# A change to a kernel

A Trainium2 kernel in raw Bass. Each change is traced through the code before it is run; then its result is given, and at the end why.

## The inputs

From the reference program:

~~~python
D_MODEL = 1024
BATCH = 1
SEQ = 512
DEPTH = 1
HEAD_DIM = 64
ATTN_GROUPS = ((128, 1), (512, 4), (2048, 16))
N_GROUPS = len(ATTN_GROUPS)
ATTN_HEADS_PER_GROUP = 4
ATTN_GROUP_WIDTH = ATTN_HEADS_PER_GROUP * HEAD_DIM
Q_BLOCK = 128
ROPE_THETA = 10000.0
RWKV_HEADS = 8
RWKV_WIDTH = RWKV_HEADS * HEAD_DIM
DECAY_LORA = 32
ICLR_LORA = 32
GATE_LORA = 96
RWKV_GN_EPS = 64e-5
D_FF = 4 * D_MODEL
PLE_DIM = 256
NORM_EPS = 1e-6
ATTN_QKV_COLS = 3 * N_GROUPS * ATTN_GROUP_WIDTH
RWKV_SPLITS = (RWKV_WIDTH, 2 * RWKV_WIDTH, 3 * RWKV_WIDTH,
               3 * RWKV_WIDTH + DECAY_LORA, 3 * RWKV_WIDTH + DECAY_LORA + ICLR_LORA)
RWKV_COLS = 3 * RWKV_WIDTH + DECAY_LORA + ICLR_LORA + GATE_LORA
GATE_COLS = 2 * D_MODEL
IN_COLS = ATTN_QKV_COLS + RWKV_COLS + GATE_COLS
N_HEADS = 8
HEAD_DIM_2 = D_MODEL // (2 * N_HEADS)
V_DIM = 2 * HEAD_DIM_2
ATT_QK_WIDTH = N_HEADS * 2 * HEAD_DIM_2
ATT_V_WIDTH = N_HEADS * V_DIM
ROPE_DIM = HEAD_DIM_2 // 4
ROPE_THETA_2 = 500000.0
def setup_inputs(seed=0):
    out = dict(first_inputs(seed))
    for name, value in second_inputs(seed + 1).items():
        if name != "x":
            out[name + "_2"] = value
    return out
def setup_inputs(seed=0):
    import zlib
    import numpy as np
    out = dict(_drawn_inputs(seed))
    spreads = {}
    factors = {'rwkv_k_k': 6.808,
     'rwkv_k_a': 3.651,
     'rwkv_ln_w': 4.302,
     'rwkv_ln_b': 4.075,
     'mix_post_norm': 4.126,
     'ffn_pre_norm': 4.496,
     'ffn_post_norm': 4.948,
     'ple_post_norm': 5.343,
     'norm_attn_g_2': 7.651,
     'lam_q1_2': 8.0,
     'lam_k1_2': 8.0,
     'lam_q2_2': 7.937,
     'lam_k2_2': 5.943,
     'subln_g_2': 8.0,
     'norm_mlp_g_2': 4.869,
     'final_norm_g_2': 2.877}
    for name, (base, spread) in spreads.items():
        noise = np.random.default_rng([zlib.crc32(name.encode()), seed]).standard_normal(out[name].shape)
        drawn = base * np.exp(spread * noise) if base else spread * noise
        out[name] = __import__('jax').numpy.asarray(drawn.astype(out[name].dtype))
    for name, factor in factors.items():
        out[name] = (out[name] * factor).astype(out[name].dtype)
    return out
~~~

## The kernel

This version passes the check below. Parts that the changes do not touch are left out, as marked.

~~~python
from contextlib import ExitStack, contextmanager
import numpy as np
import concourse.bass as bass
from concourse import mybir
F32 = mybir.dt.float32
F32R = mybir.dt.float32r
I32 = mybir.dt.int32
ALU = mybir.AluOpType
ACT = mybir.ActivationFunctionType
P = 128
T = 512
D = 1024
KT = D // P
NT = T // P
HD = 64
DFF = 4 * D
EPS = 1e-6
GN_EPS = 64e-5
NEG = -1.0e30
N_QKV = 18
N_RWKV = 14
U_QKV = 0
U_LORA = U_QKV + N_QKV
U_RKV = U_LORA + 2
U_GATE = U_LORA + N_RWKV
U_UP = U_GATE + 2 * KT
U_OUT = U_UP + KT
U_FFN = U_OUT + KT
U_PLE = U_FFN + 64
U_HEADS = U_PLE + KT
U_STEP = U_HEADS + 3
U_GATE2 = U_STEP + 32
N_EARLY = 6
U_OUT2 = U_GATE2 + 2 * KT - N_EARLY
U_FFN2 = U_OUT2 + KT
N_UNITS = U_FFN2 + 64
RING = 4
START_CLOCK = 24
MERGE_ORDER = (3, 0, 4, 1, 5, 2, 6, 7)
O_QKV = 0
O_RWKV = O_QKV + N_QKV
O_GATE = O_RWKV + N_RWKV
O_OUT = O_GATE + 2 * KT
O_FFN = O_OUT + KT
O_PLE = O_FFN + 48
O_HEADS = O_PLE + KT
O_GATE2 = O_HEADS + 3 + 31
O_OUT2 = O_GATE2 + 2 * KT - N_EARLY
O_FFN2 = O_OUT2 + KT
POOL_SPLIT_STEPS = (6, 10, 14, 18)
POOLW_STEP = 19
def step_unit(i):
    n, qt = i // 4, i % 4
    if n == 7:
        kind = ("gate", 2 + qt)
    elif qt < 3:
        kind = ("head", 3 * (n + 1) + qt)
    elif n < 4:
        kind = ("pool", n)
    else:
        kind = ("pool_weights", 0) if n == 4 else ("gate", n - 5)
    return kind, O_HEADS + 3 + i - (i > POOLW_STEP)
FILL_AHEAD = 28
FILL = {"turned": 2, "lower": 6, "mv": 1, "wu": 1, "chunks": 6, "states": 6, "mean": 2, "var": 1}
def gates_done(hp, place):
    names = list(FILL)
    before = sum(FILL[n] for n in names[:names.index(place) + 1])
    return min((FILL_AHEAD + sum(FILL.values()) * hp + before) // KT, 2 * KT)
POST_NORMS = (1, 3, 4, 7)
ADDED = (0, 1, 3, 4, 6, 7)
INPUTS = (0, 2, None, 5, 6)
PARAM_COLS = {}
def _columns():
    at = 0
    for name, n in (("mix_pre", 8), ("mix_post", 8), ("ffn_pre", 8), ("ffn_post", 8), ("ple_post", 8),
                    ("attn2", 8), ("mlp2", 8), ("final", 8), ("pool_scale", 8), ("mu", 14), ("w0", 4),
                    ("a0", 4), ("k_k", 4), ("k_a", 4), ("r_k", 4), ("ln_w", 4), ("ln_b", 4), ("subln", 1)):
        PARAM_COLS[name] = at
        at += n
    return at
N_PARAMS = _columns()
MATS = ("ident", "ones", "head_ones", "head_mean")
SCAN_MASKS = ("pair_lower", "pair_upper", "before", "upto", "lvl1", "lvl2", "lvl3", "lvl4", "lvl5")
LAM_INIT = 0.8 - 0.6 * float(np.exp(-0.0))
def shape_constants():
    i = np.arange(P)
    m = {"ident": np.eye(P), "ones": np.ones((P, P))}
    same_head = (i[:, None] // HD == i[None, :] // HD).astype(float)
    m["head_ones"], m["head_mean"] = same_head, same_head / HD
    r1, r2 = np.zeros((P, P)), np.zeros((P, P))
    for b in (0, 64):
        for j in range(32):
            r1[b + j, b + j + 32], r1[b + j + 32, b + j] = -1, 1
        for j in range(8):
            r2[b + j, b + j + 8], r2[b + j + 8, b + j] = -1, 1
    m["rot1"], m["rot2"] = r1.T, r2.T
    row, col = i[:, None], i[None, :]
    m["pair_lower"] = ((row == col + 1) & (col % 2 == 0)).astype(float)
    m["pair_upper"] = m["pair_lower"].T
    chunk = row // 64 == col // 64
    m["before"] = (chunk & (row < col)).astype(float)
    m["upto"] = (chunk & (row <= col)).astype(float)
    for l in range(1, 6):
        b = 2 ** l
        m[f"lvl{l}"] = ((row // (2 * b) == col // (2 * b)) & (row // b % 2 == 1) & (col // b % 2 == 0)).astype(float)
    mats = np.concatenate([m[n] for n in MATS], 1)
    scan_masks = np.concatenate([m[n] for n in SCAN_MASKS], 1)
    q = 4 * i[:, None]
    key = np.arange(T)[None, :]
    by4 = np.where(col <= row, 0.0, NEG)
    by16 = np.where((col <= row) & (col % 4 == row % 4), 0.0, NEG)
    masks = []
    for r in range(4):
        d = q + r - key
        masks += [np.where((d >= 0) & (d <= 128), 0.0, NEG), by4, by16]
    causal = np.where(key <= i[:, None] + 384, 0.0, NEG)
    f = i % HD
    inv1 = (10000.0 ** (-np.arange(0, HD, 2, dtype=np.float32) / np.float32(HD))).astype(np.float32)
    ang = (np.arange(T, dtype=np.float32)[None, :] * inv1[f % 32][:, None]).astype(np.float32).astype(np.float64)
    table1 = np.concatenate([np.cos(ang), np.sin(ang)], 1)
    inv2 = (500000.0 ** (-np.arange(0, 16, 2, dtype=np.float32) / np.float32(16))).astype(np.float32)
    invf2 = np.where(f < 16, inv2[f % 8], 0.0)
    small = np.zeros((P, 68))
    small[:, 0], small[:, 1], small[:, 2] = invf2, EPS, GN_EPS
    for g, w in enumerate((2, 4, 8, 16)):
        small[:, 4 + 16 * g:20 + 16 * g] = 1.0 / np.minimum(np.arange(16) + 1, w)
    c = np.ascontiguousarray
    f32 = np.float32
    return {"mats": c(mats, f32), "scan_masks": c(scan_masks, f32), "masks1": c(np.concatenate(masks, 1), f32),
            "causal": c(causal, f32), "table1": c(table1, f32), "rot1": c(m["rot1"], f32), "rot2": c(m["rot2"], f32), "small": c(small, f32)}
class Lane:
    def __init__(self, eng, sem, name):
        self.eng, self.sem, self.eng_name = eng, sem, name
        self.count, self.turn, self.each = {}, None, {}
    def value(self, name):
        n = self.count[name]
        return n + self.turn * self.each[name] if self.turn is not None else n
    def do(self, instruction, name="chain"):
        name = f"{self.eng_name}_{name}" if name == "chain" else name
        self.count[name] = self.count.get(name, 0) + 1
        instruction.then_inc(self.sem(name), 1)
        self.eng.wait_ge(self.sem(name), self.value(name))
    def ahead(self, instruction, name):
        self.count[name] = self.count.get(name, 0) + 1
        instruction.then_inc(self.sem(name), 1)
    def leaves(self, o):
        name = f"out_evicted{o % 2}"
        self.count[name] = o // 2
        return name
    @contextmanager
    def loop(self, turns, each):
        each = {(f"{self.eng_name}_chain" if k == "chain" else k): v for k, v in each.items()}
        before = dict(self.count)
        with self.eng.Fori(0, turns, 1) as g:
            self.turn, self.each = g, each
            yield g
        self.turn = None
        for k in [k for k in each if not k.startswith("out_evicted")]:
            assert self.count[k] - before.get(k, 0) == each[k], (k, self.count[k], before.get(k), each[k])
            self.count[k] += each[k] * (turns - 1)
def build(nc, a):
    ctx = ExitStack()
    with ctx:
        sems = {}
        def S(name):
            if name not in sems:
                sems[name] = ctx.enter_context(nc.semaphore(name))
            return sems[name]
        def sbuf(stack, name, shape, dt=F32):
            return stack.enter_context(nc.sbuf_tensor(name, shape, dt))
        h = sbuf(ctx, "h", [P, KT, T])
        raw = [sbuf(ctx, f"raw{i}", [P, KT, P]) for i in range(RING)]
        WH = [sbuf(ctx, f"w_high{i}", [P, KT, P], F32R) for i in range(RING)]
        WL = [sbuf(ctx, f"w_low{i}", [P, KT, P], F32R) for i in range(RING)]
        UH = sbuf(ctx, "u_high", [P, KT, T], F32R)
        UL = sbuf(ctx, "u_low", [P, KT, T], F32R)
        par = sbuf(ctx, "params", [P, N_PARAMS])
        mats = sbuf(ctx, "mats", [P, len(MATS) * P])
        small = sbuf(ctx, "small", [P, 68])
        rstd = sbuf(ctx, "rstd", [P, T])
        acc = sbuf(ctx, "acc", [P, T])
        roots = sbuf(ctx, "roots", [P, 2 * NT])
        sq = sbuf(ctx, "sq", [P, T])
        tmp = [sbuf(ctx, f"tmp{i}", [P, T]) for i in range(2)]
        PS = ctx.enter_context(nc.psum_tensor("PS", [P, 8, 512], F32))
        M = {n: mats[:, i * P:(i + 1) * P] for i, n in enumerate(MATS)}
        def col(name, j=0):
            return par[:, PARAM_COLS[name] + j:PARAM_COLS[name] + j + 1]
        def over(m, n=NT):
            return m.unsqueeze(1).to_broadcast([P, n, P])
        def flat(x):
            return x.rearrange("p a b -> p (a b)")
        def blk(x):
            return x.rearrange("p (a b) -> p a b", b=P)
        mix = ExitStack()
        OH = sbuf(mix, "o_high", [P, 2, T], F32R)
        OL = sbuf(mix, "o_low", [P, 2, T], F32R)
        att = ExitStack()
        aq = sbuf(att, "qk1", [P, 12, T])
        av = sbuf(att, "v1", [P, NT, 3, 256])
        table1 = sbuf(att, "table1", [P, 2 * T])
        rot1 = sbuf(att, "rotation1", [P, P])
        masks1 = sbuf(att, "masks1", [P, 4 * 768])
        sp1 = [sbuf(att, f"probs1_{i}", [P, 768]) for i in range(2)]
        pt1 = [sbuf(att, f"probsT1_{i}", [P, 768]) for i in range(2)]
        oA = sbuf(att, "o1", [P, 2, T])
        st = sbuf(att, "stats1", [P, 8])
        rt = sbuf(att, "rope_tmp", [P, T])
        zs = [sbuf(att, f"z_out{i}", [P, T]) for i in range(2)]
        att.close()
        YH = sbuf(mix, "y_high", [P, 4, T], F32R)
        YL = sbuf(mix, "y_low", [P, 4, T], F32R)
        rw = ExitStack()
        smask = sbuf(rw, "scan_masks", [P, len(SCAN_MASKS) * P])
        K_ = {n: smask[:, i * P:(i + 1) * P] for i, n in enumerate(SCAN_MASKS)}
        lora_w = sbuf(rw, "lora_w", [P, 512])
        lora_g = sbuf(rw, "lora_g", [P, 512])
        zp = [sbuf(rw, f"z_padded{i}", [P, T + 1]) for i in range(3)]
        la = sbuf(rw, "lora_in", [P, T])
        lg = sbuf(rw, "lora_gate", [P, T])
        G = sbuf(rw, "transitions", [P, 6, P])
        H = sbuf(rw, "chunk_inputs", [P, 7, P])
        St = sbuf(rw, "states", [P, 6, P])
        vs = sbuf(rw, "v_feature", [P, T])
        gt = sbuf(rw, "gate_feature", [P, T])
        PP = sbuf(rw, "decay_product", [P, 8, 65])
        FR, FA, FB, FK = (sbuf(rw, n, [P, T]) for n in ("r_scaled", "a_scaled", "b_scaled", "k_scaled"))
        bonus = acc
        RHS = sbuf(rw, "a_and_mv", [P, 2, NT, P])
        Bt, Kt, Vt = (sbuf(rw, n, [P, NT, P]) for n in ("b_token", "k_token", "v_token"))
        Lt, X, Y, Z = (sbuf(rw, n, [P, 2, T]) for n in ("lower_T", "inverse", "inverse_T", "product"))
        gs = [sbuf(rw, f"gate_out{i}", [P, T]) for i in range(2)]
        omka = sbuf(rw, "one_minus_ka", [P, 4])
        restart = sbuf(rw, "restart", [P, 8, 64])
        ends = sbuf(rw, "chunk_decay", [P, 8])
        scrap = sbuf(rw, "scrap", [P, 2])
        next_bonus = flat(St[:, 0:4, :])
        next_gate = flat(H[:, 0:4, :])
        rs, ks = Lt[:, 0, :], Lt[:, 1, :]
        wsum, aa = X[:, 0, :], X[:, 1, :]
        kk, ip = Y[:, 0, :], Y[:, 1, :]
        rw.close()
        late = ExitStack()
        ple = late.enter_context(nc.sbuf_tensor("ple", [P, KT, T], F32, side="right"))
        PH = sbuf(mix, "p_high", [P, 2, T], F32R)
        PL = sbuf(mix, "p_low", [P, 2, T], F32R)
        pf = sbuf(mix, "p_in", [P, 2, T])
        mg = ExitStack()
        MH = sbuf(mg, "merged_high", [P, KT, T], F32R)
        ML = sbuf(mg, "merged_low", [P, KT, T], F32R)
        gin = [sbuf(mg, f"gate_in{i}", [P, T]) for i in range(4)]
        mg.close()
        mix.close()
        ff = ExitStack()
        t8 = sbuf(ff, "branch_out", [P, KT, T])
        FH = sbuf(ff, "hidden_high", [P, 16, T], F32R)
        FL = sbuf(ff, "hidden_low", [P, 16, T], F32R)
        ff.close()
        late.close()
        b2 = ExitStack()
        aT = sbuf(b2, "attn_out2", [P, KT, T])
        poolT = sbuf(b2, "pool_out2", [P, KT, T])
        b2w = ExitStack()
        rot2 = sbuf(b2w, "rotation2", [P, P])
# ... lines 265 to 278 left out
        DH = sbuf(b2p, "pool_high", [P, 4, T], F32R)
        DL = sbuf(b2p, "pool_low", [P, 4, T], F32R)
# ... lines 281 to 290 left out
        def late_gates(m):
            return (tmp[0][:], tmp[1][:]) if m % 2 else (sq[:], acc[:])
        z_dram = nc.dram_tensor("z_spill", (N_RWKV, P, T), F32, kind="Internal").ap()
        gate_dram = nc.dram_tensor("gate_spill", (2 * KT, P, T), F32, kind="Internal").ap()
        def half_columns(x, l, half):
            return x.rearrange("p (q h b) -> p q h b", h=2, b=2 ** l)[:, :, half, :]
        def evicted(o):
            return S(f"out_evicted{o % 2}"), o // 2 + 1
# ... lines 299 to 318 left out
            def split(s, arrived, free):
                pool.wait_ge(S(f"raw_in{s}"), arrived)
                if free is not None:
                    pool.wait_ge(S("units_done"), free)
                    pool.sem_inc(S("slot_taken"), 1)
                lane.do(nc.gpsimd.tensor_scalar(flat(WH[s][:]), flat(raw[s][:]), 1.0, 0.0, ALU.mult, ALU.add),
                        "split_high")
                nc.gpsimd.tensor_tensor(flat(WL[s][:]), flat(raw[s][:]), flat(WH[s][:]).bitcast(F32),
                                        ALU.subtract).then_inc(S("split_done"), 1)
# ... lines 328 to 353 left out
        def _(pe):
            def mm(out, lhsT, rhs, start=True, stop=True):
                return nc.tensor.matmul(out, lhsT, rhs, start=start, stop=stop)
            def product(out, s, slices, high, low, wait_slice=None, start=True, stop=True, after_slice=None):
                for n, (k, r) in enumerate(slices):
                    if wait_slice is not None:
                        wait_slice(r)
                    first, last = start and n == 0, stop and n == len(slices) - 1
                    mm(out, WH[s][:, k, :], high[:, r, :], first, False)
                    mm(out, WH[s][:, k, :], low[:, r, :], False, False)
                    i = mm(out, WL[s][:, k, :], high[:, r, :], False, last)
                    if after_slice is not None and n < len(slices) - 1:
                        after_slice(r)
                return i
            ALL = [(k, k) for k in range(KT)]
            def unit(u, o, high, low, wait_slice=None, after_slice=None):
                pe.wait_ge(S("split_done"), u + 1)
                if u == U_STEP + POOLW_STEP + 1:
                    pe.wait_ge(S("pool_copied"), KT)
                if o >= 2:
                    pe.wait_ge(*evicted(o - 2))
                product(PS[:, o % 2, :], u % RING, ALL, high, low, wait_slice, after_slice=after_slice)\
                    .then_inc(S("units_done"), 1)
            class Filler:
                def __init__(self, u, o, n):
                    self.u, self.o, self.left, self.k = u, o, n * KT, 0
                def slices(self, n):
                    for _ in range(min(n, self.left)):
                        if self.k == 0:
                            pe.wait_ge(S("split_done"), self.u + 1)
                            pe.wait_ge(*evicted(self.o - 2))
                        x = product(PS[:, self.o % 2, :], self.u % RING, [(self.k, self.k)], UH, UL,
                                    start=self.k == 0, stop=self.k == KT - 1)
                        self.k, self.left = self.k + 1, self.left - 1
                        if self.k == KT:
                            x.then_inc(S("units_done"), 1)
                            self.k, self.u, self.o = 0, self.u + 1, self.o + 1
            def units_loop(u, o, n, high, low):
                with pe.Fori(0, n // 4, 1) as g:
                    for j in range(4):
                        pe.wait_ge(S("split_done"), g * 4 + (u + j + 1))
                        pe.wait_ge(S(f"out_evicted{(o + j) % 2}"), g * 2 + (o + j) // 2)
                        product(PS[:, (o + j) % 2, :], (u + j) % RING, ALL, high, low)\
                            .then_inc(S("units_done"), 1)
            def sum_tokens(squares, first, last):
                for t in range(NT):
                    x = mm(PS[:, 4 + t, 0:1], squares[:, t * P:(t + 1) * P], M["ones"][:, 0:1], first, last)
                return x
            def keep_clock(n):
                for _ in range(n):
                    mm(PS[:, 2, 0:P], M["ones"], M["ones"])
            def spread(n):
                pe.wait_ge(S("diag_ready"), n + 1)
                mm(PS[:, 3, :], M["ones"], acc[:]).then_inc(S("rms_spread"), 1)
            def post_norm(n):
                keep_clock(10)
                pe.wait_ge(S("squares_summed"), KT * (ADDED.index(n) + 1))
                sum_tokens(acc[:], True, True).then_inc(S("norm_summed"), 1)
                keep_clock(6)
                spread(n)
                if n != 7:
                    keep_clock(18)
            def first_units(u, o, n, squares):
                def add_squares(k):
                    pe.wait_ge(S("squared"), KT * n + k + 1)
                    x = sum_tokens(squares[:, k, :], k == 0, k == KT - 1)
                    if k == KT - 1:
                        x.then_inc(S("norm_summed"), 1)
# ... lines 422 to 429 left out
            def input_split(n):
                return lambda k: pe.wait_ge(S("u_low"), KT * n + k + 1)
# ... lines 432 to 470 left out
            def turn_probs(i):
                pe.wait_ge(S("probs"), i + 1)
                if i >= 1:
                    pe.wait_ge(S("probs_copied"), i)
                for j in range(6):
                    x = nc.tensor.transpose(PS[:, 4 + j // 4, (j % 4) * P:(j % 4 + 1) * P],
                                            sp1[i % 2][:, j * P:(j + 1) * P], M["ident"])
                x.then_inc(S("probs_turned"), 1)
            def values(i):
                r, n = i // 4, i % 4
                row = 64 * (n % 2)
                pe.wait_ge(S("probs_copied"), i + 1)
                if i >= 2:
                    pe.wait_ge(S("o_copied"), i - 1)
                out = PS[row:row + 64, 6 + i % 2, 0:P]
                for j in range(6):
                    g, t = (0, j) if j < 4 else (j - 3, r)
                    x = mm(out, av[:, t, g, n * 64:(n + 1) * 64], pt1[i % 2][:, j * P:(j + 1) * P],
                           j == 0, j == 5)
                x.then_inc(S("o_done"), 1)
# ... lines 491 to 502 left out
            def lora(bank, w, x, rows, hp):
                mm(PS[:, bank, :], w[rows, hp * P:(hp + 1) * P], x[rows, :]).then_inc(S("lora_done"), 1)
            def key_norm(hp):
                pe.wait_ge(S("k_squared"), hp + 1)
                mm(PS[:, 2, :], M["head_ones"], sq[:]).then_inc(S("k_summed"), 1)
            def bonus_and_gate(hp):
                pe.wait_ge(S("rk_ready"), hp + 1)
                mm(PS[:, 6, :], M["head_ones"], tmp[1][:]).then_inc(S("rk_summed"), 1)
                lora(7, lora_g, lg, slice(0, 96), hp)
# ... lines 512 to 521 left out
            for hp in range(4):
                for n, (src, bank) in enumerate(((FA, 2), (FB, 3), (vs, 5), (FK, 4))):
# ... lines 524 to 530 left out
                    for t in range(NT):
                        x = nc.tensor.transpose(PS[:, bank, t * P:(t + 1) * P], src[:, t * P:(t + 1) * P], M["ident"])
                    x.then_inc(S("turned"), 1)
                gates.slices(FILL["turned"])
                def tokens(banks, lhsT, rhs, signal):
                    for t in range(NT):
                        b = slice(t * P, (t + 1) * P)
                        for e in range(2):
                            r = slice(64 * e, 64 * e + 64)
                            x = mm(PS[:, banks[e], b], lhsT[r, b], rhs[r, b])
                            if signal and t == NT - 1:
                                x.then_inc(S(signal), 1)
# ... lines 543 to 546 left out
                tokens((3, 5), FB, FA, "upper_done")
                gates.slices(FILL["lower"])
                pe.wait_ge(S("bonus_ready"), hp + 1)
                pe.wait_ge(S("lora_used"), 3 * hp + 3)
# ... lines 551 to 568 left out
                for e in range(2):
# ... lines 570 to 573 left out
                    x.then_inc(S("mv_done"), 1)
                gates.slices(FILL["mv"])
                for e in range(2):
                    pe.wait_ge(S("mv_copied"), 2 * hp + e + 1)
# ... lines 578 to 580 left out
                    x.then_inc(S("wu_done"), 1)
                gates.slices(FILL["wu"])
                if hp < 3:
                    key_norm(hp + 1)
                WU = Z[:].rearrange("p w (t n) -> p w t n", t=NT)
# ... lines 586 to 597 left out
                def parts(ch):
                    r, t = slice(64 * (ch % 2), 64 * (ch % 2) + 64), ch // 2
                    return r, t, slice(t * P, (t + 1) * P)
# ... lines 601 to 609 left out
                x.then_inc(S("chunks_done"), 1)
                gates.slices(FILL["chunks"])
                pe.wait_ge(S("chunks_ready"), 9 * (hp + 1))
                pe.wait_ge(S("q_ready"), hp + 1)
                pe.wait_ge(S("y0_ready"), hp + 1)
                for ch in range(1, 7):
# ... lines 616 to 619 left out
                    if hp < 3 and ch == 1:
                        lora(4, lora_w, la, slice(0, 32), hp + 1)
                        lora(5, lora_w, la, slice(32, 64), hp + 1)
                    gates.slices(FILL["states"] // 6)
                pe.wait_ge(S("state_ready"), 6 * hp + 6)
                for ch in range(1, 8):
# ... lines 626 to 632 left out
                mm(PS[:, 5, :], M["head_mean"], FK[:]).then_inc(S("mean_done"), 1)
                gates.slices(FILL["mean"])
                pe.wait_ge(S("y_squared"), hp + 1)
                mm(PS[:, 4, :], M["head_mean"], sq[:]).then_inc(S("var_done"), 1)
                gates.slices(FILL["var"])
            def attention_and_embedding(m):
                u, b = U_UP + m, 2 + 3 * (m % 2)
                pe.wait_ge(S("split_done"), u + 1)
                product(PS[:, b + 2, :], u % RING, [(6, 0), (7, 1)], PH, PL)
                product(PS[:, b, :], u % RING, [(0, 0), (1, 1)], OH, OL)
# ... lines 643 to 686 left out
            def after_heads(c, o):
                pe.wait_ge(*evicted(o))
                if c >= 1:
                    pe.wait_ge(S("head_input"), c)
                src = tmp[o % 2]
                if c % 3 < 2:
                    x = mm(PS[:, 2, :], rot2[:], src[:])
                else:
                    for t in range(NT):
                        x = nc.tensor.transpose(PS[:, 2, t * P:(t + 1) * P], src[:, t * P:(t + 1) * P], M["ident"])
                x.then_inc(S("head_turned"), 1)
            def scores2(i):
                n, qt = i // 4, i % 4
                if qt == 0:
                    pe.wait_ge(S("head_input"), 3 * n + 3)
                if i >= 1:
                    pe.wait_ge(S("masked2"), 2 * i)
                for c in range(2):
                    r = slice(64 * c, 64 * c + 64)
                    x = mm(PS[:, 4 + c, 0:P * (qt + 1)], q2[n % 2][r, qt * P:(qt + 1) * P],
                           k2[n % 2][r, 0:P * (qt + 1)])
                x.then_inc(S("scores2"), 1)
            def turn_weights(i):
                qt = i % 4
                pe.wait_ge(S("weights2"), i + 1)
                if i >= 1:
                    pe.wait_ge(S("weights_copied"), i)
                for j in range(qt + 1):
                    x = nc.tensor.transpose(PS[:, 3, j * P:(j + 1) * P], e2[i % 2][:, 0, j * P:(j + 1) * P], M["ident"])
                x.then_inc(S("weights_turned"), 1)
            def values2(i):
                n, qt = i // 4, i % 4
                pe.wait_ge(S("weights_copied"), i + 1)
                if qt == 0 and n >= 1:
                    pe.wait_ge(S("a_copied"), n)
                for j in range(qt + 1):
                    x = mm(PS[:, 6, qt * P:(qt + 1) * P], v2[n % 2][:, j, :], pt2[i % 2][:, j * P:(j + 1) * P],
                           j == 0, j == qt)
                x.then_inc(S("a_done"), 1)
            def head_sum(n):
                pe.wait_ge(S("a_squared"), n + 1)
                if n:
                    pe.wait_ge(S("a_scaled"), n)
                for t in range(NT):
                    x = mm(PS[:, 7, t:t + 1], sq[:, t * P:(t + 1) * P], M["ones"][:, 0:1])
                x.then_inc(S("a_summed"), 1)
            def head_spread(n):
                pe.wait_ge(S("a_diag"), n + 1)
                mm(PS[:, 7, :], M["ones"], acc[:]).then_inc(S("a_spread"), 1)
            def pool_products():
                u = U_STEP + POOLW_STEP
                pe.wait_ge(S("split_done"), u + 1)
                for m in range(KT):
                    pe.wait_ge(S("pooled_low"), m // 2 + 1)
                    if m == 0:
                        pe.wait_ge(*evicted(step_unit(POOLW_STEP - 1)[1]))
                        pe.wait_ge(*evicted(step_unit(POOLW_STEP - 2)[1]))
                    if m >= 2:
                        pe.wait_ge(S("pool_copied"), m - 1)
                    product(PS[:, m % 2, :], u % RING, [(m, m // 2)], DH, DL)\
                        .then_inc(S("pool_done") if m < KT - 1 else S("units_done"), 1)
# ... lines 748 to 788 left out
        def _(act):
            lane = Lane(act, S, "act")
            def f(out, in_, func, name="chain", **more):
                lane.do(nc.scalar.activation(out, in_, func, **more), name)
            def ahead(out, in_, func, name, **more):
                lane.ahead(nc.scalar.activation(out, in_, func, **more), name)
# ... lines 795 to 803 left out
            def split_high(n, m, gain, norm, squares=None):
                if gain:
                    ahead(UH[:, m, :], h[:, m, :], ACT.Identity, "u_high", scale=col(gain, m))
                else:
                    ahead(UH[:, m, :], h[:, m, :], ACT.Copy, "u_high")
                if norm is not None:
                    ahead(squares[:, m, :], h[:, m, :], ACT.Square, "squared")
            def square(src, norm, m):
                added = KT * ADDED.index(norm) + m
                if added:
                    act.wait_ge(S("squares_summed"), added)
                f(sq[:], src, ACT.Square, "squared")
            def root(n):
                if n == 0:
                    act.wait_ge(S("small_in"), 16)
                f(roots[:, 0:NT], small[:, 4:4 + NT], ACT.Sqrt)
                act.wait_ge(S("norm_summed"), n + 1)
                f(roots[:, 0:NT], PS[:, 4:8, 0], ACT.Sqrt, "rooted", scale=1.0 / D, bias=small[:, 1:2])
                if n not in POST_NORMS:
                    act.wait_ge(S("rms_spread"), n + 1)
                    f(rstd[:], PS[:, 3, :], ACT.Copy, "rstd_ready")
# ... lines 825 to 853 left out
            def load_z(j, b):
                act.dma_start(zp[b][:, 1:T + 1], z_dram[j]).then_inc(S(f"z_in{b}"), 16)
            def load_rkv(hp):
                for b in range(3):
                    if hp:
                        act.wait_ge(S("shifted"), 3 * hp + (2, 0, 1)[b])
                    load_z(2 + 3 * hp + b, b)
# ... lines 861 to 866 left out
            def store_gates(n):
                for j in range(stored[0], n):
                    act.wait_ge(*evicted(O_GATE + j))
                    act.dma_start(gate_dram[j], gs[j % 2][:]).then_inc(S(f"gate_stored{j % 2}"), 16)
                stored[0] = n
            def key_root(hp):
                act.wait_ge(S("kk_raw"), hp + 1)
                f(sq[:], kk, ACT.Square, "k_squared")
                act.wait_ge(S("k_summed"), hp + 1)
                f(sq[:], PS[:, 2, :], ACT.Sqrt, "k_root")
            def lora_sigmoids(hp):
                act.wait_ge(S("lora_done"), 3 * hp + 1)
                f(wsum, PS[:, 4, :], ACT.Sigmoid, "lora_used", bias=col("w0", hp))
                act.wait_ge(S("lora_done"), 3 * hp + 2)
                f(aa, PS[:, 5, :], ACT.Sigmoid, "lora_used", bias=col("a0", hp))
            def decays(hp):
                act.wait_ge(S("decay_summed"), hp + 1)
                c = float(np.exp(-0.5))
                f(PP[:, :, 1:65], ip.rearrange("p (c t) -> p c t", c=8), ACT.Exp, "decayed", scale=-c)
                f(ip, ip, ACT.Exp, "decayed", scale=c)
                f(scrap[:, 0:1], small[:, 1:2], ACT.Sqrt)
            def split_output(hp):
                act.wait_ge(S("y_final"), hp + 1)
                f(YH[:, hp, :], tmp[1][:], ACT.Copy, "y_high")
            def output_gate(hp):
                act.wait_ge(S("lora_done"), 3 * hp + 3)
                f(next_gate if hp else gt[:], PS[:, 7, :], ACT.Copy, "lora_used")
# ... lines 894 to 897 left out
            WU = Z[:].rearrange("p w (t n) -> p w t n", t=NT)
# ... lines 899 to 903 left out
            for hp in range(4):
                act.wait_ge(S("turned"), 4 * hp + 1)
                for e in range(2):
                    f(RHS[:, e, :, 0:64], blk(PS[:, 2, :])[:, :, 64 * e:64 * e + 64], ACT.Copy, "token_a")
                act.wait_ge(S("turned"), 4 * hp + 2)
                f(Bt[:], blk(PS[:, 3, :]), ACT.Copy, "token_a")
                if hp:
                    output_gate(hp)
                    store_gates(gates_done(hp - 1, "var"))
                if hp < 3:
                    load_rkv(hp + 1)
# ... lines 915 to 931 left out
                f(FK[:], PS[:, 7, :], ACT.Copy, "y0_ready")
                store_gates(gates_done(hp, "wu"))
                store_gates(gates_done(hp, "chunks"))
                if hp < 3:
                    lora_sigmoids(hp + 1)
# ... lines 937 to 947 left out
                f(sq[:], PS[:, 4, :], ACT.Sqrt, "y_root", bias=small[:, 2:3])
                store_gates(gates_done(hp, "states"))
            split_output(3)
            def load_gates(m):
                if m >= 2:
                    act.wait_ge(S("merged_low"), m - 1)
                for j in range(2):
                    b = 2 * (m % 2) + j
                    act.dma_start(gin[b][:], gate_dram[2 * m + j]).then_inc(S(f"gate_in{b}"), 16)
            def squash_gates(m):
                for j in range(2):
                    b = 2 * (m % 2) + j
                    act.wait_ge(S(f"gate_in{b}"), 16 * (m // 2 + 1))
                    f(gin[b][:], gin[b][:], ACT.Sigmoid, "gate_ready")
# ... lines 962 to 999 left out
            def updated(n, m):
                act.wait_ge(S("h_new"), KT * n + m + 1)
# ... lines 1002 to 1033 left out
            def head_root(n):
                act.wait_ge(S("a_summed"), n + 1)
                f(roots[:, 0:NT], PS[:, 7, 0:NT], ACT.Sqrt, "a_root", scale=1.0 / P, bias=small[:, 1:2])
# ... lines 1037 to 1073 left out
            def squash_late_gates(m):
                for j in range(2):
                    act.wait_ge(*evicted(O_GATE2 + 2 * m + j - N_EARLY))
                    f(late_gates(m)[j], late_gates(m)[j], ACT.Sigmoid, "gated")
# ... lines 1078 to 1092 left out
        def _(dve):
            lane = Lane(dve, S, "dve")
            def tt(out, x, y, op, name="chain"):
                lane.do(nc.vector.tensor_tensor(out, x, y, op), name)
            def ts(out, x, s1, op1, name="chain", s2=None, op2=ALU.bypass):
                if s2 is None:
                    lane.do(nc.vector.tensor_scalar(out, x, s1, None, op1), name)
                else:
                    lane.do(nc.vector.tensor_scalar(out, x, s1, s2, op1, op2), name)
            def stt(out, x, s, y, op1, op2, name="chain"):
                lane.do(nc.vector.scalar_tensor_tensor(out=out, in0=x, scalar=s, in1=y, op0=op1, op1=op2), name)
            def copy(out, x, name="chain"):
                lane.do(nc.vector.tensor_copy(out, x), name)
            def recip(out, x):
                lane.do(nc.vector.reciprocal(out, x))
            MUL, ADD, SUB = ALU.mult, ALU.add, ALU.subtract
            def split_low(n, m, gain):
                dve.wait_ge(S("u_high"), KT * n + m + 1)
                if gain:
                    lane.ahead(nc.vector.scalar_tensor_tensor(
                        out=UL[:, m, :], in0=h[:, m, :], scalar=col(gain, m), in1=UH[:, m, :].bitcast(F32),
                        op0=MUL, op1=SUB), "u_low")
                else:
                    lane.ahead(nc.vector.tensor_tensor(UL[:, m, :], h[:, m, :], UH[:, m, :].bitcast(F32), SUB),
                               "u_low")
            def add_squares(norm, m, src):
                dve.wait_ge(S("squared"), KT * norm + m + 1)
                if m == 0:
                    copy(acc[:], src, "squares_summed")
                else:
                    tt(acc[:], acc[:], src, ADD, "squares_summed")
            def norm_scale(n):
                dve.wait_ge(S("rooted"), n + 1)
                recip(roots[:, NT:2 * NT], roots[:, 0:NT])
                tt(blk(acc[:]), over(M["ident"]), roots[:, NT:2 * NT].unsqueeze(2).to_broadcast([P, NT, P]), MUL,
                   "diag_ready")
                if n in POST_NORMS:
                    dve.wait_ge(S("rms_spread"), n + 1)
                else:
                    dve.wait_ge(S("rstd_ready"), {0: 1, 2: 2, 5: 3, 6: 4}[n])
            def evict(o, u, dst):
                dve.wait_ge(S("units_done"), u + 1)
                tt(dst, PS[:, o % 2, :], rstd[:], MUL, lane.leaves(o))
# ... lines 1136 to 1139 left out
            def finish_qkv(o):
                if o < 12:
                    tt(rt[:], tmp[o % 2][:], table1[:, 0:T], MUL)
                    dve.wait_ge(S("rotated"), o + 1)
                    tt(tmp[o % 2][:], PS[:, 2 + o % 2, :], table1[:, T:2 * T], MUL)
                    tt(aq[:, o, :], rt[:], tmp[o % 2][:], ADD, "roped")
                else:
                    i = o - 12
                    dve.wait_ge(S("v_turned"), i + 1)
                    copy(av[:, :, i // 2, (i % 2) * P:(i % 2 + 1) * P], blk(PS[:, 4 + o % 2, :]), "v_token")
# ... lines 1150 to 1186 left out
            def shift(b, j, out, n):
                dve.wait_ge(S(f"z_in{b}"), 16 * n)
                tt(tmp[0][:], zp[b][:, 0:T], zp[b][:, 1:T + 1], SUB)
                stt(out, tmp[0][:], col("mu", j), zp[b][:, 1:T + 1], MUL, ADD, "shifted")
            taken = [0]
            def take_gates(n):
                for j in range(taken[0], n):
                    if j >= 2:
                        dve.wait_ge(S(f"gate_stored{j % 2}"), 16 * (j // 2))
                    evict(O_GATE + j, U_GATE + j, gs[j % 2][:])
                taken[0] = n
# ... lines 1198 to 1202 left out
            def ch(x):
                return x.rearrange("p (c t) -> p c t", c=8)
            def rkv(hp):
                shift(1, 4 + hp, ks, hp + 1)
                if hp:
                    dve.wait_ge(S("wu_done"), 2 * hp)
                ts(kk, ks, col("k_k", hp), MUL, "kk_raw")
                shift(2, 8 + hp, vs[:], hp + 1)
                shift(0, hp, rs, hp + 1)
            def sum_decay(hp):
                dve.wait_ge(S("lora_used"), 3 * hp + 1)
                lane.do(nc.vector.tensor_tensor_scan(
                    ip, flat(restart[:]), wsum, 0.0, MUL, ADD), "decay_summed")
            def adjust_k(hp):
                dve.wait_ge(S("lora_used"), 3 * hp + 2)
                ts(tmp[0][:], aa, col("k_a", hp), MUL, s2=omka[:, hp:hp + 1], op2=ADD)
                tt(ks, ks, tmp[0][:], MUL)
            def weigh_rk(hp):
                stt(tmp[1][:], rs, col("r_k", hp), ks, MUL, MUL, "rk_ready")
            def normalize_k(hp):
                dve.wait_ge(S("k_root"), hp + 1)
                ts(sq[:], sq[:], 1e-12, ALU.max)
                recip(sq[:], sq[:])
                tt(kk, kk, sq[:], MUL)
            def scale_a(hp):
                dve.wait_ge(S("decayed"), 2 * hp + 2)
                stt(ch(FA[:]), ch(kk), -1.0, PP[:, :, 0:64], MUL, MUL, "scaled")
            def scale_b():
                tt(aa, kk, aa, MUL)
                tt(FB[:], aa, ip, MUL, "scaled")
            def scale_r():
                tt(ch(FR[:]), ch(rs), PP[:, :, 1:65], MUL, "scaled")
                copy(ends[:], PP[:, :, 64])
            def scale_k():
                tt(FK[:], ks, ip, MUL, "scaled")
            def bonuses(hp):
                dve.wait_ge(S("rk_summed"), hp + 1)
                tt(next_bonus if hp else bonus[:], PS[:, 6, :], vs[:], MUL, "bonus_ready")
# ... lines 1241 to 1270 left out
            for hp in range(4):
                dve.wait_ge(S("turned"), 4 * hp + 3)
                copy(Vt[:], blk(PS[:, 5, :]), "token_d")
                dve.wait_ge(S("turned"), 4 * hp + 4)
                copy(Kt[:], blk(PS[:, 4, :]), "token_d")
                if hp:
                    bonuses(hp)
                    take_gates(gates_done(hp - 1, "var"))
                for e in range(2):
                    dve.wait_ge(S("lower_done"), 2 * hp + e + 1)
# ... lines 1281 to 1311 left out
                if hp < 3:
                    dve.wait_ge(S("mv_done"), 2 * hp + 2)
                    rkv(hp + 1)
                    normalize_k(hp + 1)
                take_gates(gates_done(hp, "wu"))
                dve.wait_ge(S("qy_done"), hp + 1)
                tt(FR[:], FR[:], PS[:, 6, :], ADD, "q_ready")
# ... lines 1319 to 1332 left out
                dve.wait_ge(S("chunks_ready"), 9 * (hp + 1))
                take_gates(gates_done(hp, "chunks"))
                for c in range(1, 7):
                    dve.wait_ge(S("state_done"), 6 * hp + c)
# ... lines 1337 to 1356 left out
                if hp < 3:
                    scale_k()
                    scale_r()
                take_gates(gates_done(hp, "states"))
            for part in range(9):
                finish_part(3, part)
            take_gates(gates_done(3, "var"))
            def merge(m, before, x, y, first, second, high, low):
                tt(x, x, first, MUL)
                tt(y, y, second, MUL)
                tt(x, x, y, ADD, "merged")
                dve.wait_ge(S("merged_high"), before + 1)
                tt(low[:, m, :], x, high[:, m, :].bitcast(F32), SUB, "merged_low")
# ... lines 1370 to 1377 left out
            def update_all(post, n, gain, norm):
                for m in range(KT + 2):
                    if m < KT:
                        lane.ahead(nc.vector.scalar_tensor_tensor(
                            out=t8[:, m, :], in0=t8[:, m, :], scalar=col(post, m), in1=PS[:, 3, :],
                            op0=MUL, op1=MUL), "branch_scaled")
                    if m >= 2:
                        split_low(n, m - 2, gain)
                if norm is not None:
                    norm_scale(norm)
# ... lines 1388 to 1449 left out
            def head_diag(n):
                dve.wait_ge(S("a_root"), n + 1)
                recip(roots[:, NT:2 * NT], roots[:, 0:NT])
                tt(blk(acc[:]), over(M["ident"]), roots[:, NT:2 * NT].unsqueeze(2).to_broadcast([P, NT, P]), MUL,
                   "a_diag")
            def head_scale(n):
                dve.wait_ge(S("a_spread"), n + 1)
                stt(aT[:, n, :], aT[:, n, :], lamw[:, 6:7], PS[:, 7, :], MUL, MUL, "a_scaled")
            def finish_head(c, o):
                n = c // 3
                dve.wait_ge(S("head_turned"), c + 1)
                if c % 3 == 2:
                    copy(v2[n % 2][:], blk(PS[:, 2, :]), "head_input")
                else:
                    tt(rt2[:], tmp[o % 2][:], cosv, MUL)
                    tt(tmp[o % 2][:], PS[:, 2, :], sinv, MUL)
                    tt((q2, k2)[c % 3][n % 2][:], rt2[:], tmp[o % 2][:], ADD, "head_input")
            for z in (pz, pa, pb):
                lane.do(nc.vector.memset(z[:, 0:16], 0.0))
            def pool_windows(j, part):
                out = (pa, pb)[j % 2]
                for l in ((0, 1), (2, 3), ())[part]:
                    if l <= j:
                        cur, nxt = (pz if l == 0 else (pa, pb)[(l - 1) % 2]), (pa, pb)[l % 2]
                        tt(nxt[:, 16:16 + T], cur[:, 16:16 + T], cur[:, 16 - 2 ** l:16 - 2 ** l + T], ADD)
                if part == 2:
                    tt(out[:, 16:32], out[:, 16:32], small[:, 4 + 16 * j:20 + 16 * j], MUL)
                    ts(out[:, 32:16 + T], out[:, 32:16 + T], 1.0 / (2, 4, 8, 16)[j], MUL)
                    tt(pz[:, 16:16 + T], out[:, 16:16 + T], pz[:, 16:16 + T], SUB, "pool_diff")
# ... lines 1479 to 1553 left out
def kernel(**inputs):
# ... lines 1555 to 1558 left out
    def unit(w, c, n=P):
        w = w[:, c:c + n]
        if n < P:
            w = np.concatenate([w, np.zeros((D, P - n), w.dtype)], 1)
        return w.reshape(KT, P, P).transpose(1, 0, 2)
# ... lines 1564 to 1572 left out
    def feed_forward(w_up, w_down):
        for half in range(2):
            for j in range(16):
                yield unit(w_up, P * (16 * half + j))
            for m in range(KT):
                for w in range(2):
                    yield unit(w_down[2048 * half + 1024 * w:2048 * half + 1024 * (w + 1)], P * m)
# ... lines 1580 to 1612 left out
    aps = {k: nc.dram_tensor(f"in_{k}", v.shape, mybir.dt.from_np(v.dtype), kind="ExternalInput").ap()
           for k, v in arrays.items()}
    aps["out"] = nc.dram_tensor("out_0", (P, KT, T), F32, kind="ExternalOutput").ap()
# ... lines 1616 to 1620 left out
~~~

## The check

Each version is built for the chip and then run in the instruction-level simulator with its race detector on. The run must end, and the outputs must be finite and agree with the reference within bounds. A version can fail by a data race, a semaphore race, a deadlock, NaN or inf, wrong values, a read of memory that it has not written, or a refusal by the build. The simulator fills memory that was never written with NaN and refuses most reads of bytes that still belong to an earlier tile. The race detector takes semaphore waits and drains, with what follows from them, as order. Queue order serves between TensorE's matmuls and transposes, except in the row-tile case below; on another engine it does not order a compute instruction's write after an earlier compute instruction's read, whatever the distance. It also counts as data races, when nothing orders them, two engines on one PSUM bank and 32-partition quadrant, reads included; two matmuls from different row tiles of one tiling mode into one bank and quadrant; and two Pool instructions in which different Q7 cores both read or both write the same 16 partitions, the cores being counted from each operand's start partition. A wait on an engine's compute instruction covers its earlier compute instructions. Most reads of SBUF or PSUM bytes last written under another tensor's name are refused, padding included.

## Change 1, to the kernel above

~~~diff
--- before.py
+++ after.py
@@ -61,7 +61,7 @@
         kind = ("pool_weights", 0) if n == 4 else ("gate", n - 5)
     return kind, O_HEADS + 3 + i - (i > POOLW_STEP)
 FILL_AHEAD = 28
-FILL = {"turned": 2, "lower": 6, "mv": 1, "wu": 1, "chunks": 6, "states": 6, "mean": 2, "var": 1}
+FILL = {"turned": 1, "lower": 6, "mv": 0, "wu": 0, "chunks": 5, "states": 6, "mean": 4, "var": 3}
 def gates_done(hp, place):
     names = list(FILL)
     before = sum(FILL[n] for n in names[:names.index(place) + 1])
~~~

### Trace

1. The diff has one hunk, the `FILL` dictionary. Slices become turned 2→1, mv 1→0, wu 1→0, chunks 6→5, mean 2→4, var 1→3; lower and states stay at 6. It touches the PE `gates.slices(...)` calls (PSUM banks 0 and 1, `units_done`), and, through `gates_done`, DVE `take_gates` (`out_evicted*`, `gs`) and ACT `store_gates` (`gate_stored*`). No shape or buffer changes.

2. Totals. Old sum: 2+6+1+1+6+6+2+1 = 25. New sum: 1+6+0+0+5+6+4+3 = 25. 28 + 4·25 = 128 = 16 gates × 8 slices, so every gate finishes. `FILL["states"] // 6` is still 1 for each of six trips. `slices(0)` runs `range(0)` and emits nothing.

3. New cumulative slices after turned / lower=mv=wu / chunks / states / mean / var:
 - hp0: 29/35/40/46/50/53, gates done 3/4/5/5/6/6.
 - hp1: 54/60/65/71/75/78, done 6/7/8/8/9/9.
 - hp2: 79/85/90/96/100/103, done 9/10/11/12/12/12.
 - hp3: 104/110/115/121/125/128, done 13/13/14/15/15/16.
 PE issues its slices with this same table, so each `evict` wait `units_done >= u + 1` names a unit PE has issued by that named place.

4. Can PE block on `evicted(self.o - 2)` while DVE needs later PE work? Gate j starts at slice 8j and needs gate j-2 taken.
 - Gate 5 (slice 40, states hp0) needs gate 3: taken at wu.
 - Gate 6 (48, mean hp0) needs 4: taken at chunks.
 - Gate 8 (64, chunks hp1) needs 6: taken at wu.
 - Gate 9 (72, mean hp1) needs 7: chunks.
 - Gate 11 (88, chunks hp2) needs 9: wu.
 - Gate 12 (96, mean hp2) needs 10: chunks.
 - Gate 13 (104, lower hp3) needs 11: states hp2.
 - Gate 14 (112, chunks hp3) needs 12: wu hp3.
 - Gate 15 (120, states hp3) needs 13: chunks hp3.
 The wu take follows `normalize_k(hp + 1)`, which needs `key_norm(hp+1)`; PE issues that after the wu slices and before chunks. No cycle appears there.

5. Gates 7 (slice 56, lower hp1) and 10 (80, lower hp2) need gates 5 and 8. The old table took these at states (50//8 = 6, 75//8 = 9); now states gives 5 and 8. They move to `take_gates(gates_done(hp - 1, "var"))`, after `bonuses(hp)`. Does `bonuses` need PE work beyond the lower slices? PE follows `gates.slices(FILL["lower"])` directly with `pe.wait_ge(S("bonus_ready"), hp + 1)`, so the `rk_summed` matmul must already precede it or the passing code would hang. The four `turned` groups also precede lower. That circle does not form.

6. ACT now truly waits in `store_gates(gates_done(hp - 1, "var"))` for that eviction. It already ran `output_gate(hp)`, whose `lora_done` wait follows `rk_summed` in `bonus_and_gate`. DVE then needs only `turned`, `rk_summed`, `units_done` and `gate_stored`. PE waits in lines 524 to 530 are left out; the printed ACT producers `token_a` and `lora_used` are before the store.

7. Reuse of `gs`: `dve.wait_ge(S(f"gate_stored{j % 2}"), 16 * (j // 2))`. j=5 wants 32, gates 1 and 3; gate 3 is stored at wu hp0. j=8 wants 64; gate 6 stored at wu hp1. j=9 wants gate 7, stored at chunks hp1. j=10 wants gate 8, stored at the top of hp2. j=11 wants gate 9, wu hp2. j=12, 13, 14, 15 want 10, 11, 12, 13, stored at chunks hp2, states hp2, wu hp3, chunks hp3. Each store precedes without depending on its taker.

8. Did an old `units_done` wait order something by accident? The shortened waits are at states hp0 and hp1, and at wu hp2 and hp3. After states, DVE next waits `turned` and ACT likewise, each covering earlier PE work. After wu comes `qy_done`; hp0 and hp1 already waited at wu only for a gate finished in lower. Nothing printed loses its order.

9. PSUM: gate 5 sits in bank 1 (o=37) until gate 7, while gate 6 fills bank 0. The eviction wait precedes the `start=True` slice, so no reader meets a writer. By the Trainium skill's PSUM page a `start=True` matmul clears accumulation bits only in its own bank and quadrants, and only filler slices are shown in banks 0 and 1 during the loop, so moving them leaves the groups whole.

10. Weighing: the riskiest new access is the late eviction of gates 5 and 8 beside ACT's store wait; the `bonus_ready` wait right after the lower slices closes it. The remaining doubt is in left-out waits. The forecast is a pass.

Verdict before the run: it passes the check (chance of passing: 90 in 100).

### Result

The version passed the check.

## Why change 1 passed

A near version deadlocked:

~~~text
DeadlockException: Deadlock detected!
simulate(): machine quiescent with 19 timeline(s) still parked — deadlock:
  Core 0: ACT waits for PE, PE waits for ACT.
  The program has branches, so an instruction said to be still to come may never run.
  Core 0: ACT is stuck at I-7785 (Activation, kernel.py:792): k_summed (Sem138) is 3 and must be >= 4. PE I-2783 (Matmult, kernel.py:356) would add 1, but comes 3 instructions after I-2779, where PE is stuck.
  Core 0: PE is stuck at I-2779 (Matmult, kernel.py:356): out_evicted1 (Sem123) is 20 and must b
~~~

From that version to this one:

~~~diff
--- before.py
+++ after.py
@@ -62,5 +62,5 @@
     return kind, O_HEADS + 3 + i - (i > POOLW_STEP)
 FILL_AHEAD = 28
-FILL = {"turned": 2, "lower": 7, "mv": 1, "wu": 1, "chunks": 4, "states": 6, "mean": 2, "var": 2}
+FILL = {"turned": 1, "lower": 6, "mv": 0, "wu": 0, "chunks": 5, "states": 6, "mean": 4, "var": 3}
 def gates_done(hp, place):
     names = list(FILL)
~~~

The tightest place is the stretch of PE slices from `turned` to `wu`. On DVE, `take_gates(gates_done(hp, "wu"))` comes after `normalize_k(hp + 1)`, which waits for `k_root`. ACT makes `k_root` only after `k_summed`, and PE issues `key_norm(hp+1)` only after `gates.slices(FILL["wu"])`. So in hp 1 and 2 a gate j that starts by `wu` may need only a gate j-2 already taken at the top of the pass, by `take_gates(gates_done(hp - 1, "var"))`. In hp 3 the `if hp < 3` branches are skipped and this circle is absent: the starting kernel begins gate 14 in its `wu` slice there (slice 112), takes gate 12 only at `wu`, and passes.

The near version counts 87, 88 and 89 slices at lower, mv and wu of hp 2. Its wu slice is slice 88, which starts gate 11 and waits for gate 9. The top of hp 2 took only 78 // 8 = 9 gates, 0 to 8. Gate 9 has o = 32 + 9 = 41, so PE needs `out_evicted1` at 41 // 2 + 1 = 21; the message shows 20. ACT waits for `k_summed` >= 4, which is `key_norm(3)`.

The new `FILL` stops at 85 slices there, so gate 11 starts in chunks, after `key_norm(3)`. The last gates started by wu in hp 1 and 2 are 7 and 10; they need 5 and 8, and the top takes reach exactly 5 and 8. The rule comes from the code's waits; the message confirms it.

On a chip. No chip run of this version is shown, and a pass in the simulator leaves that open.

The trace in hindsight. The forecast was right. Step 4 decided it: it tests each gate's start against the take of gate j-2 and states that the wu take follows `normalize_k`, whose PE matmul comes after the wu slices. Step 5 adds gates 7 and 10. Recounted, the tables in steps 3, 4, 7 and 8 hold.

Step 10 ranks gates 5 and 8 with `bonus_ready` as the riskiest place; the near run shows the `key_norm` circle of step 4 was the one within reach. Gate 4, which starts in lower of hp 0 and needs gate 2, was not tested; its take lies in left-out lines. Step 5 infers the place of `bonus_and_gate` from the passing code, and step 6 leaves PE's unseen waits open. The pass settles these doubts for the simulator.

To carry over. When filler work is redistributed between the waits of an in-order engine, list for each filler unit its first slice and the eviction it needs. Then check that the evicting engine reaches that eviction without a result the filler's engine issues later.
